# A change to a kernel

A Trainium2 kernel in raw Bass. Each change is traced through the code before it is run; then its result is given, and at the end why.

## The inputs

From the reference program:

~~~python
D_MODEL = 1024
BATCH = 1
SEQ = 128
DEPTH = 2
DEC_BATCH = 1
DEC_SEQ = 256
PAST_LEN = 128
GRID_W = 64
EPS = 1e-6
HEADS_A = 4
DK_A = 128
DV_A = 128
CONV_K = 5
CHUNK_A = 64
HEADS_B = 4
DK_B = 64
DV_B = 128
CHUNK_B = 64
HEADS_C = 8
KV_HEADS_C = 2
HEAD_DIM_C = 64
GROUP_C = HEADS_C // KV_HEADS_C
WINDOW = 128
Q_BLOCK = 128
ROPE_BASE = 10000.0
N_EXPERTS = 16
D_EXPERT = 512
EC_CAPACITY = 2
ADA_CHUNKS = 6
IN_SIZES = (
    HEADS_A * DK_A, HEADS_A * DK_A, HEADS_A * DV_A, HEADS_A * DV_A,
    HEADS_A, HEADS_A, HEADS_A, HEADS_A,
    HEADS_B * DK_B, HEADS_B * DK_B, HEADS_B * DV_B, HEADS_B * DV_B,
    HEADS_B, HEADS_B, HEADS_B, HEADS_B,
    HEADS_C * HEAD_DIM_C, KV_HEADS_C * HEAD_DIM_C, KV_HEADS_C * HEAD_DIM_C,
    D_MODEL, D_MODEL, D_MODEL,
)
N_IN = sum(IN_SIZES)
CONV_CH_A = 2 * HEADS_A * DK_A + HEADS_A * DV_A
kernel_name = "hybrid_diffusion_delta_mlstm_swa_ec_step"
~~~

The reference program's inputs, by name, type and shape:

~~~text
x_prompt: float32 [1, 128, 1024]
x_sample: float32 [1, 256, 1024]
cache_attn_k: float32 [1, 2, 128, 2, 64]
cache_attn_v: float32 [1, 2, 128, 2, 64]
state_delta: float32 [1, 2, 2, 4, 128, 128]
state_mlstm_c: float32 [1, 2, 2, 4, 64, 128]
state_mlstm_n: float32 [1, 2, 2, 4, 64]
state_mlstm_m: float32 [1, 2, 2, 4]
c: float32 [1, 1024]
c_ctx: float32 [1024]
ada_w: float32 [2, 1024, 6144]
ada_b: float32 [2, 6144]
norm1_g: float32 [2, 1024]
norm2_g: float32 [2, 1024]
w_in: float32 [2, 1024, 7456]
conv_qkv_a: float32 [2, 5, 1536]
delta_a_log: float32 [2, 2, 4]
delta_dt_bias: float32 [2, 2, 4]
delta_norm_g: float32 [2, 128]
mlstm_i_bias: float32 [2, 2, 4]
mlstm_f_bias: float32 [2, 2, 4]
mlstm_norm_g: float32 [2, 128]
attn_sink: float32 [2, 8]
w_branch_a: float32 [2, 512, 1024]
w_branch_b: float32 [2, 512, 1024]
w_branch_c: float32 [2, 512, 1024]
w_out: float32 [2, 1024, 1024]
w_router: float32 [2, 1024, 16]
w_expert_gate: float32 [2, 16, 1024, 512]
w_expert_up: float32 [2, 16, 1024, 512]
w_expert_down: float32 [2, 16, 512, 1024]
final_norm_g: float32 [1024]
~~~

## The kernel

This version passes the check below. Parts that the changes do not touch are left out, as marked.

~~~python
from contextlib import ExitStack
import concourse.bass as bass
from concourse import mybir
F32 = mybir.dt.float32
ALU = mybir.AluOpType
ACT = mybir.ActivationFunctionType
AX = mybir.AxisListType.X
D = 1024
KT = D // 128
SEQ, DSEQ, PAST = 128, 256, 128
N = SEQ + DSEQ
TILES = N // 128
GROUPS = ((0, 0, SEQ), (1, SEQ, N))
DEPTH = 2
EPS = 1e-6
# ... lines 16 to 48 left out
    def at(self, l, step):
        return l * self.per + self.base + self.number[step]
    def before(self, l):
        return l * self.per + self.base
    def mark(self, step):
        assert self.steps[self.made % self.per] == step, (self.steps[self.made % self.per], step)
        self.made += 1
        return self.sem
    def looped(self, turns, body):
        self.made += (turns - 1) * body
def const_columns():
# ... lines 60 to 65 left out
    tabs["ones"] = np.ones((128, 128))
# ... lines 67 to 100 left out
    where, cols, at = {}, [], 0
# ... lines 102 to 106 left out
def build_step(nc, args):
# ... lines 108 to 113 left out
    with ExitStack() as ctx:
# ... lines 115 to 118 left out
        PS = ctx.enter_context(nc.psum_tensor("PS", [128, 8, 512], F32))
# ... lines 120 to 132 left out
        arena = sb("arena", 22304)
# ... lines 134 to 139 left out
        def carve(base, at, *shape):
            n = 1
            for s in shape:
                n *= s
            assert at + n <= base.shape[1], (at, n)
            v = base[:, at:at + n]
            if len(shape) == 2:
                v = v.rearrange("p (a b) -> p a b", a=shape[0])
            if len(shape) == 3:
                v = v.rearrange("p (a b c) -> p a b c", a=shape[0], b=shape[1])
            if len(shape) == 4:
                v = v.rearrange("p (a b c d) -> p a b c d", a=shape[0], b=shape[1], c=shape[2])
            return v
        class Place:
            def __init__(self, base, at=0):
                self.base, self.at = base, at
            def __call__(self, *shape):
# ... lines 157 to 159 left out
                v = carve(self.base, self.at, *shape)
# ... lines 161 to 196 left out
        rden = P(H)
        ss4 = P(H)
        logit = P(TILES, NE)
        aff = P(TILES, NE)
        aff_x = P(TILES, NE)
        smx = P(TILES)
        rank = P(TILES, NE)
        rtmp = P(3, NE)
        w_rt = P(KT, NE)
        m_out = P(8)
        A = Place(arena)
        yT = [A(H, N) for _ in range(3)]
        phase0 = A.at
        A = Place(arena, phase0)
        qkvT = A(3 * H, N)
        pads_at = arena[:, A.at:A.at + 4 * PADW]
# ... lines 213 to 225 stand in the diff
        kb_tok = A(TILES, 256)
        v_aug = A(TILES, H, VA)
        ob_s = A(TILES, 512)
        hb_tok = A(TILES, H, 128)
        Cst = A(2, 2, 2, VA)
        T512 = [A(H, 128) for _ in range(8)]
        (G3, g3b, Rm, Em, Pm, PTm, hb_n, sq_b) = T512
        kw = A(H, DKB)
        QCw = A(H, VA)
        num = A(H, VA)
        A = Place(arena, phase0)
        qcT = A(4, N)
        kcT = A(N)
        kv_tok = A(TILES, 256)
        ck_tok = A(128)
# ... lines 241 to 247 left out
        mixT = carve(arena, arena.shape[1] - KT * N, KT, N)
        sig_a = carve(arena, arena.shape[1] - (KT + 1) * N, N)
        A = Place(arena, phase0 + KT * N)
# ... lines 251 to 253 left out
        A = Place(arena, 0)
# ... lines 255 to 260 left out
        rk = carve(arena, e0 + TILES * D + 2 * NE * 128, NE, 128)
        rk_tmp = carve(arena, e0 + TILES * D, NE, 128)
        rk_m = carve(arena, e0 + TILES * D + NE * 128, NE, 128)
        diag = carve(arena, 0, 2, NE, 128)
        ye = carve(arena, e0 + TILES * (D + 2 * NE * SLOT_E), 2, D)
        A = Place(arena, e0)
        silu_g = A(512)
        hid = A(2, 512)
        hidT = A(2, 4, ROWS)
        xs_e = A(2, KT, ROWS)
        x_tok = carve(arena, phase0, TILES, D)
        cond_rows = carve(arena, phase0 + TILES * D, 128)
        y_tok = x_tok
        rng = range
        steps = {
            "ring_used": [("block", i) for i in rng(LAYER_BLOCKS)],
            "pre_pe": ["rows", "x"], "pre_act": ["vec", "x"], "pre_dve": ["clear", "x"],
            "ada_pe": ["vec"] + [s for n in rng(3) for s in [("rows", n, b) for b in rng(4)] + [("tr", n)]],
            "ada_act": ["vec", "rate"] + [("rows", n, b) for n in rng(3) for b in rng(4)], "ada_dve": [("mod", n) for n in rng(3)],
# ... lines 280 to 289 stand in the diff
               + ([("row", b + 1), ("tok", b + 1)] if b + 1 < NB else []) + [("os", b, 0), ("ws", b, 1)]
               + ([("kk", b + 1)] if b + 1 < NB else []) + [("os", b, 1)]],
            "delta_act": [("er", 0), ("dec", 0)]
            + [s for b in rng(NB) for s in [("ltc", b)] + [("wc", b, i, h) for i in rng(5) for h in rng(2)]
               + [("atc", b), ("wtc", b)] + ([("er", b + 1), ("dec", b + 1)] if b + 1 < NB else [])],
            "delta_dve": [("g2", 0), ("d", 0), ("vk", 0), ("qk", 0), ("la", 0)]
            + [s for b in rng(NB) for s in [("x0", b)] + [("x", b, i, h) for i in rng(5) for h in rng(2)] + [("u", b)]
               + ([("g2", b + 1)] if b + 1 < NB else []) + [("vn", b, 0)] + ([("d", b + 1)] if b + 1 < NB else [])
               + [("s", b, 0), ("vn", b, 1)] + ([("vk", b + 1)] if b + 1 < NB else []) + [("s", b, 1)]
               + ([("qk", b + 1), ("la", b + 1)] if b + 1 < NB else [])],
            "delta_pool": [("m", b) for b in rng(NB)],
            "z_pe": [("z", j) for j in (0, 1, 2, 3)] + ["ss"], "z_act": [("z", j) for j in (0, 1, 2, 3)] + ["sq", "root"],
            "z_dve": ["root", ("y", 0)],
            "mp_pe": [("qk", j) for j in rng(4)] + [("kt", t) for t in rng(3)] + [("v", t) for t in rng(3)]
            + [("o", t) for t in rng(3)],
            "mp_act": [("qk", j) for j in rng(4)] + [("o", t) for t in rng(3)],
            "mp_dve": ["ones"] + [("kt", t) for t in rng(3)] + [("v", t) for t in rng(3)],
# ... lines 307 to 312 left out
            + ["root"] + [("yt", t) for t in rng(3)],
# ... lines 314 to 316 left out
            + ["ss"] + [("y", t) for t in rng(3)],
# ... lines 318 to 343 left out
            "ex_act": [(e, s) for e in rng(NE) for s in ("silu", "ht", "d")],
# ... lines 345 to 348 left out
        T = {name: Track(sem(name), s, base(name)) for name, s in steps.items()}
# ... lines 350 to 369 left out
        done = {name: T[name].sem for name in T}
        def at(name, l, step):
            return T[name].at(l, step)
        def at_block(l, eg, i, back=0):
            return at("ring_used", l, ("block", i)) - 3 * back + eg * (3 * E_UNROLL)
        def at_expert(name, l, eg, step, back=0):
# ... lines 376 to 518 left out
        def _(pe):
            mm = nc.tensor.matmul
            ident, ones = K("ident"), K("ones")
# ... lines 522 to 541 left out
            def column_sums(l, which):
                pe.wait_ge(done["nrm_act"], at("nrm_act", l, f"sq{which}"))
                for k in range(KT):
                    ins = mm(PS[:, 5, 0:N], ones, norm_sq[:, k, :], start=k == 0, stop=k == KT - 1)
                ins.then_inc(T["nrm_pe"].mark(f"ss{which}"), 1)
# ... lines 547 to 556 left out
            with pe.Fori(0, DEPTH) as l:
# ... lines 558 to 576 left out
                    ins.then_inc(T["ada_pe"].mark(("tr", n)), 1)
                for b in range(4):
                    blk = ada_block(blk, 0, b, b)
                ada_turn(0, 7)
                pe.wait_ge(done["nrm_act"], at("nrm_act", l, "h0"))
                for t in range(TILES):
                    for k in range(KT):
                        ins = mm(PS[:, 4, 32 * t:32 * t + 32], hT[:, k, 128 * t:128 * t + 128], w_small[:, k, :],
                                 start=k == 0, stop=k == KT - 1)
                ins.then_inc(T["gate_pe"].mark("proj"), 1)
                def conv_channels(blk, j):
                    if j % 4 == 0:
                        landed(l, blk)
                    if j >= 4:
                        pe.wait_ge(done["conv_act"], at("conv_act", l, ("pad", j - 4)))
                    channels(blk, j % 4, PS[:, j % 4, 0:N]).then_inc(T["conv_pe"].mark(("p", j)), 1)
# ... lines 593 to 598 stand in the diff
                for t in range(TILES):
                    for d in range(2):
                        mm(PS[:, 6, 16 * t + 8 * d:16 * t + 8 * d + 8], K(f"tri{d}"), g_lf[:, t, d, :], start=True, stop=True)
                gl = g_lf.rearrange("p t d h -> p (t d h)")
                for n, m in enumerate(("block", "half0", "half1")):
                    ins = mm(PS[:, 6, 48 + 48 * n:96 + 48 * n], K(m), gl, start=True, stop=True)
# ... lines 605 to 615 stand in the diff
                    pe.wait_ge(done["delta_dve"], at("delta_dve", l, ("g2", b)))
                    mm(PS[:, 0, :], ones, G2.rearrange("p h s -> p (h s)"), start=True, stop=True)\
                        .then_inc(T["delta_pe"].mark(("row", b)), 1)
                def delta_tok(b):
                    t = BATCHES[b][0]
                    tok = slice(128 * t, 128 * t + 128)
                    for h in range(H):
                        tr(PS[:, 1, 128 * h:128 * h + 128], qkvT[:, 4 + h, tok])
                        ins = tr(PS[:, 2, 128 * h:128 * h + 128], qkvT[:, 8 + h, tok])
                    ins.then_inc(T["delta_pe"].mark(("tok", b)), 1)
                def delta_kk(b):
                    t = BATCHES[b][0]
                    tok = slice(128 * t, 128 * t + 128)
                    for h in range(H):
                        mm(PS[:, 3, 128 * h:128 * h + 128], qkvT[:, 4 + h, tok], qkvT[:, 4 + h, tok], start=True, stop=True)
                        ins = mm(PS[:, 4, 128 * h:128 * h + 128], qkvT[:, h, tok], qkvT[:, 4 + h, tok], start=True, stop=True)
                    ins.then_inc(T["delta_pe"].mark(("kk", b)), 1)
                def z_channels(j, bank):
# ... lines 634 to 639 stand in the diff
                for b, (t, d, g) in enumerate(BATCHES):
                    more = b + 1 < NB
                    if b in EARLY_ADA:
                        blk = ada_block(blk, EARLY_ADA[b][0], 5, EARLY_ADA[b][1])
                        pe.wait_ge(done["ada_act"], at("ada_act", l, ("rows", *EARLY_ADA[b])))
                    if b in EARLY_Z:
                        z_channels(EARLY_Z[b], 5)
                        pe.wait_ge(done["z_act"], at("z_act", l, ("z", EARLY_Z[b])))
                    pe.wait_ge(done["delta_dve"], at("delta_dve", l, ("la", b)))
                    for h in range(H):
                        ins = tr(PS[:, 5, 128 * h:128 * h + 128], Lm[:, h, :])
                    ins.then_inc(T["delta_pe"].mark(("lt", b)), 1)
                    if b in ADA_TURN:
                        ada_turn(ADA_TURN[b], 4)
                    if b in LATE_ADA:
# ... lines 655 to 658 left out
                    for i in range(5):
                        for hf in range(2):
                            pe.wait_ge(done["delta_dve"], at("delta_dve", l, ("x0", b) if i == 0 else ("x", b, i - 1, hf)))
                            for n, h in enumerate(heads_of(hf)):
                                ins = mm(PS[:, 6 - hf, 128 * n:128 * n + 128], Mb[i][:, h, :], X[:, h, :], start=True, stop=True)
                            ins.then_inc(T["delta_pe"].mark(("w", b, i, hf)), 1)
                        for hf in range(2):
                            pe.wait_ge(done["delta_act"], at("delta_act", l, ("wc", b, i, hf)))
                            for n, h in enumerate(heads_of(hf)):
                                mm(PS[:, (7, 0)[hf], 128 * n:128 * n + 128], XT[:, h, :], Wm[:, h, :], start=True, stop=True)
                                ins = mm(PS[:, (7, 0)[hf], 256 + 128 * n:384 + 128 * n], Wm[:, h, :], XT[:, h, :],
# ... lines 670 to 675 left out
                    for h in range(H):
                        mm(PS[:, 1, 128 * h:128 * h + 128], XT[:, h, :], vb[:, h, :], start=True, stop=True)
                        ins = mm(PS[:, 2, 128 * h:128 * h + 128], kbg[:, h, :], XT[:, h, :], start=True, stop=True)
# ... lines 679 to 683 left out
                    for c in range(2):
# ... lines 685 to 697 left out
                        if more and c == 1:
                            if b in LATE_ADA:
                                pe.wait_ge(done["ada_act"], at("ada_act", l, ("rows", *LATE_ADA[b])))
                            if b in LATE_Z:
                                pe.wait_ge(done["z_act"], at("z_act", l, ("z", LATE_Z[b])))
                            if b in ADA_TURN:
                                pe.wait_ge(done["ada_dve"], at("ada_dve", l, ("mod", ADA_TURN[b])))
                            delta_kk(b + 1)
                        pe.wait_ge(done["delta_dve"], at("delta_dve", l, ("vn", b, c)))
                        for h in range(H):
                            mm(PS[:, 6, CH * h:CH * h + CH], S[:, h, :], qd[:, h, ch], start=True, stop=False)
                            mm(PS[:, 6, CH * h:CH * h + CH], vn[ch, h, :], aT[ch, h, ch], start=False, stop=True)
                        for h in range(H):
                            ins = mm(PS[:, 7, 128 * h:128 * h + 128], kd[ch, h, :], vn[ch, h, :], start=True, stop=True)
                        ins.then_inc(T["delta_pe"].mark(("os", b, c)), 1)
                z_channels(3, 4)
                pe.drain().then_inc(used(blk), 1)
                blk += 1
                pe.wait_ge(done["z_act"], at("z_act", l, "sq"))
# ... lines 717 to 727 stand in the diff
                    ins = tokens(blk, t, PS[:, 4 + t % 2, 0:256], 256, 512)
                    ins.then_inc(T["mp_pe"].mark(("kt", t)), 1)
                pe.drain().then_inc(used(blk), 1)
                blk += 1
                landed(l, blk)
                for t in range(TILES):
                    if t == 2:
                        pe.wait_ge(done["mp_dve"], at("mp_dve", l, ("v", 0)))
                    ins = tokens(blk, t, PS[:, 6 + t % 2, :])
                    ins.then_inc(T["mp_pe"].mark(("v", t)), 1)
                pe.drain().then_inc(used(blk), 1)
                blk += 1
                landed(l, blk)
                pe.wait_ge(done["mp_act"], at("mp_act", l, ("qk", 3)))
                for t in range(TILES):
# ... lines 743 to 764 left out
                def mlstm_row(b):
                    pe.wait_ge(done["ml_dve"], at("ml_dve", l, ("g3", b)))
                    mm(PS[:, 0, :], ones, G3.rearrange("p h s -> p (h s)"), start=True, stop=True)\
# ... lines 768 to 949 left out
                for t in range(TILES):
                    pe.wait_ge(done["rt_dve"], at("rt_dve", l, ("diag", t)))
                    for n in range(4):
                        ins = mm(PS[:, 4 * (t % 2) + n, :], ones, diag[:, t % 2, 4 * n:4 * n + 4, :].rearrange("p e s -> p (e s)"),
# ... lines 954 to 962 left out
                        ins.then_inc(T["rt_pe"].mark(("ht", t, u)), 1)
                pe.wait_ge(done["rt_dve"], at("rt_dve", l, "sel"))
                pe.wait_ge(done["rt_act"], at("rt_act", l, ("ht", 2, 1)))
                for j in range(NE // 2):
                    if j >= 2:
                        pe.wait_ge(done["rt_dve"], at("rt_dve", l, ("sg", j - 2)))
                    for t in range(TILES):
                        ins = tr(PS[:, j % 2, 128 * t:128 * t + 128], selG[:, t, 2 * j:2 * j + 2, :].rearrange("p e s -> p (e s)"))
                    ins.then_inc(T["rt_pe"].mark(("sg", j)), 1)
                for k in range(KT):
                    if k >= 2:
                        pe.wait_ge(done["rt_dve"], at("rt_dve", l, ("xs", k - 2)))
                    for t in (1, 2):
                        mm(PS[:, 2 + k % 2, :], h_tok[:, t, 128 * k:128 * k + 128], sel[:, t, :, 0:CAP_S],
                           start=t == 1, stop=t == 2)
# ... lines 978 to 985 stand in the diff
                           selGT[:, ds(eg * (E_UNROLL // 2) + p, 1), :].rearrange("p a n -> p (a n)"),
                           start=True, stop=True).then_inc(T["exc_pe"].mark((p, k)), 1)
                base_blk = blk
                with pe.Fori(0, NE // E_UNROLL) as eg:
                    pe.wait_ge(done["rt_dve"], at("rt_dve", l, ("xs", KT - 1)))
                    pe.wait_ge(done["rt_pool"], at("rt_pool", l, "clear"))
                    for u in range(E_UNROLL):
                        gu = base_blk + 3 * u
                        pe.wait_ge(done["ex_pool"], at_expert("ex_pool", l, eg, (u, "xs")))
                        landed(l, gu, eg * E_UNROLL)
                        landed(l, gu + 1, eg * E_UNROLL)
                        for k in range(KT):
                            for n in range(2):
                                ins = mm(PS[64 * n:64 * n + ROWS, u % 2, :],
                                         xs_e[:, u % 2, k, :],
                                         block_view(gu + n)[:, k, :], start=k == 0, stop=k == KT - 1)
                                if k == KT - 1:
                                    ins.then_inc(used(gu + n), 1)
# ... lines 1004 to 1015 stand in the diff
                        pe.wait_ge(done["ex_act"], at_expert("ex_act", l, eg, (u, "d"), 2))
                        for f in range(4):
                            for n in range(2):
                                ins = mm(PS[64 * n:64 * n + ROWS, 4 + u % 2, :], hidT[:, u % 2, f, :],
                                         block_view(gu + 2, 4)[:, f, 512 * n:512 * n + 512], start=f == 0, stop=f == 3)
                        ins.then_inc(used(gu + 2), 1)
                    pe.wait_ge(done["ex_act"], at_expert("ex_act", l, eg, (E_UNROLL - 1, "d")))
                    pe.wait_ge(done["ex_dve"], at_expert("ex_dve", l, eg, (E_UNROLL - 1, "d")))
                    combine(eg, 1)
                T["ring_used"].looped(NE // E_UNROLL, 3 * E_UNROLL)
                T["ex_pe"].looped(NE // E_UNROLL, E_UNROLL)
                T["exc_pe"].looped(NE // E_UNROLL, E_UNROLL // 2 * KT)
            pe.wait_ge(final_dve, 1)
            for k in range(KT):
                ins = mm(PS[:, 5, 0:N], ones, norm_sq[:, k, :], start=k == 0, stop=k == KT - 1)
# ... lines 1031 to 1038 left out
        def _(act):
# ... lines 1040 to 1051 left out
            def norm(l, which, sh, a):
# ... lines 1053 to 1057 left out
                f(norm_sq, xT, ACT.Square).then_inc(T["nrm_act"].mark(f"sq{which}"), 1)
                act.wait_ge(done["nrm_pe"], at("nrm_pe", l, f"ss{which}"))
                f(rstd[:, :], PS[:, 5, 0:N], ACT.Sqrt, bias=EPS, scale=1.0 / D).then_inc(T["nrm_act"].mark(f"sqrt{which}"), 1)
# ... lines 1061 to 1065 left out
                for k in range(KT):
                    for g, a0, a1 in GROUPS:
                        n = 2 * (KT * which + k) + g
                        ins = f(hT[:, k, a0:a1], hT[:, k, a0:a1], ACT.Identity, bias=mod[:, sh + k, g:g + 1],
                                scale=affine[:, n:n + 1])
# ... lines 1071 to 1079 left out
            with act.Fori(0, DEPTH) as l:
# ... lines 1081 to 1085 left out
                act.wait_ge(done["gate_dve"], at("gate_dve", l, "biased"))
                f(gates[:, :, 0:8], gates[:, :, 0:8], ACT.Exp, scale=-1.0)
                f(soft, soft, ACT.Exp, scale=-1.0)
                act.drain().then_inc(T["gate_act"].mark("exp"), 1)
                f(soft, soft, ACT.Ln, bias=1.0).then_inc(T["gate_act"].mark("ln"), 1)
                act.wait_ge(done["gate_dve"], at("gate_dve", l, "args"))
                f(e_cum, cum[:, :, :, 0:H], ACT.Exp)
                for c in range(2):
                    f(e_chunk[:, c], chunk_tot[:, c, :, :, 0:H], ACT.Exp)
                f(kd_f, kd_f, ACT.Exp).then_inc(T["gate_act"].mark("ecum"), 1)
                for j in range(13):
                    if j < 12:
                        act.wait_ge(done["conv_pe"], at("conv_pe", l, ("p", j)))
                        if j >= 4:
                            act.wait_ge(done["conv_dve"], at("conv_dve", l, ("conv", j - 4)))
                        copy(pads[:, j % 4, 2:2 + SEQ], PS[:, j % 4, 0:SEQ])
                        copy(pads[:, j % 4, 6 + SEQ:6 + N], PS[:, j % 4, SEQ:N]).then_inc(T["conv_act"].mark(("pad", j)), 1)
                    if j:
                        act.wait_ge(done["conv_dve"], at("conv_dve", l, ("conv", j - 1)))
# ... lines 1105 to 1124 stand in the diff
                    f(flat(dec), flat(dec), ACT.Exp, scale=-1.0).then_inc(T["delta_act"].mark(("dec", b)), 1)
                def z_out(j, bank):
                    act.wait_ge(done["z_pe"], at("z_pe", l, ("z", j)))
                    f(silu_z[:, j, :], PS[:, bank, 0:N], ACT.Silu).then_inc(T["z_act"].mark(("z", j)), 1)
                delta_decay(0)
                for b in range(NB):
                    if b in EARLY_ADA:
                        ada_out(*EARLY_ADA[b], 5)
                    if b in EARLY_Z:
                        z_out(EARLY_Z[b], 5)
                    act.wait_ge(done["delta_pe"], at("delta_pe", l, ("lt", b)))
                    copy(flat(LT), PS[:, 5, :]).then_inc(T["delta_act"].mark(("ltc", b)), 1)
                    if b in LATE_ADA:
                        ada_out(*LATE_ADA[b], 3)
                    if b in LATE_Z:
# ... lines 1140 to 1142 left out
                            act.wait_ge(done["delta_pe"], at("delta_pe", l, ("w", b, i, hf)))
                            copy(flat(Wm)[:, 256 * hf:256 * hf + 256], PS[:, 6 - hf, 0:256])\
                                .then_inc(T["delta_act"].mark(("wc", b, i, hf)), 1)
                    act.wait_ge(done["delta_pe"], at("delta_pe", l, ("at", b)))
                    copy(flat(aT), PS[:, 5, :]).then_inc(T["delta_act"].mark(("atc", b)), 1)
                    act.wait_ge(done["delta_pe"], at("delta_pe", l, ("uw", b)))
                    copy(flat(wT), PS[:, 2, :]).then_inc(T["delta_act"].mark(("wtc", b)), 1)
                    if b + 1 < NB:
                        delta_decay(b + 1)
                z_out(3, 4)
                act.wait_ge(done["delta_dve"], at("delta_dve", l, ("s", NB - 1, 1)))
                f(qkvT[:, 4:8, :], yT[0], ACT.Square).then_inc(T["z_act"].mark("sq"), 1)
                act.wait_ge(done["z_pe"], at("z_pe", l, "ss"))
                f(qkvT[:, 4:8, :], PS[:, 4:8, 0:N], ACT.Sqrt, bias=EPS, scale=1.0 / 128).then_inc(T["z_act"].mark("root"), 1)
                for j in range(4):
# ... lines 1158 to 1163 stand in the diff
                def mlstm_exps(b):
                    act.wait_ge(done["ml_dve"], at("ml_dve", l, ("args", b)))
                    f(exps_b[:, b % 2], args_b, ACT.Exp).then_inc(T["ml_act"].mark(("ex", b)), 1)
                    f(flat(Em), flat(Em), ACT.Exp).then_inc(T["ml_act"].mark(("E", b)), 1)
                def gate_of_a(c):
                    act.wait_ge(done["ma_pe"], at("ma_pe", l, ("g", c)))
                    f(sig_a, PS[:, 7, 0:N], ACT.Sigmoid).then_inc(T["ma_act"].mark(("sig", c)), 1)
                mlstm_exps(0)
                gate_of_a(0)
                for b in range(NB):
                    act.wait_ge(done["ml_pe"], at("ml_pe", l, ("pt", b)))
                    copy(flat(PTm), PS[:, 2, :]).then_inc(T["ml_act"].mark(("ptc", b)), 1)
                    if b + 1 < NB:
                        mlstm_exps(b + 1)
                    gate_of_a(b + 1)
                gate_of_a(KT - 1)
                act.wait_ge(done["ml_dve"], at("ml_dve", l, "ss"))
                f(stab[:, 0:12], stab[:, 0:12], ACT.Sqrt, bias=EPS, scale=1.0 / 128).then_inc(T["ml_act"].mark("root"), 1)
# ... lines 1182 to 1185 left out
                for j in range(4):
                    act.wait_ge(done["ap_pe"], at("ap_pe", l, ("q", j)))
                    f(qcT[:, j, :], PS[:, j, 0:N], ACT.Copy, scale=DC ** -0.5).then_inc(T["ap_act"].mark(("q", j)), 1)
# ... lines 1189 to 1192 left out
                def exponentials(u):
                    keys = SEQ if u // 2 == 0 else PAST + DSEQ
                    act.wait_ge(done["at_dve"], at("at_dve", l, ("mx", u)))
                    for j in range(4):
                        f(prob[:, u % 2, j, 0:keys], prob[:, u % 2, j, 0:keys], ACT.Exp, bias=nmax[:, u % 2, j:j + 1],
# ... lines 1198 to 1231 left out
                with act.Fori(0, NE // E_UNROLL) as eg:
                    act.wait_ge(done["rt_pool"], at("rt_pool", l, "clear"))
                    for u in range(E_UNROLL):
                        gu = PLAIN_BLOCKS + 3 * u
                        act.wait_ge(done["ring_used"], at_block(l, eg, gu + 1))
                        f(silu_g[64:64 + ROWS], PS[0:ROWS, u % 2, :], ACT.Silu).then_inc(T["ex_act"].mark((u, "silu")), 1)
# ... lines 1238 to 1245 left out
            f(rstd[:, :], PS[:, 5, 0:N], ACT.Sqrt, bias=EPS, scale=1.0 / D).then_inc(final_act, 1)
# ... lines 1247 to 1252 left out
        def _(v):
            V = nc.vector
            TT, TS, STT, RED = V.tensor_tensor, V.tensor_scalar, V.scalar_tensor_tensor, V.tensor_reduce
# ... lines 1256 to 1258 left out
            def norm(l, which):
                v.wait_ge(done["nrm_act"], at("nrm_act", l, f"sqrt{which}"))
                V.reciprocal(rstd[:, :], rstd[:, :]).then_inc(T["nrm_dve"].mark(f"rstd{which}"), 1)
# ... lines 1262 to 1264 left out
            V.memset(ada_rows[:, :], 0.0)
            V.memset(bias_b[:, 0:8], 0.0).then_inc(T["pre_dve"].mark("clear"), 1)
            v.wait_ge(T["pre_pe"].sem, T["pre_pe"].at(0, "x"))
            V.tensor_copy(xT[:, 4:8, :], PS[:, 4:8, 0:N]).then_inc(T["pre_dve"].mark("x"), 1)
            v.wait_ge(T["pre_act"].sem, T["pre_act"].at(0, "x"))
            v.drain()
            with v.Fori(0, DEPTH) as l:
                V.memset(pads, 0.0)
# ... lines 1273 to 1293 left out
                STT(soft, gates, -1.0, gates, ALU.mult, ALU.max).then_inc(T["gate_dve"].mark("biased"), 1)
# ... lines 1295 to 1303 left out
                V.reciprocal(beta, beta)
# ... lines 1305 to 1307 left out
                ins.then_inc(T["gate_dve"].mark("lf"), 1)
                v.wait_ge(done["gate_pe"], at("gate_pe", l, "cum"))
                V.tensor_copy(cum.rearrange("p t d h -> p (t d h)"), PS[:, 6, 0:48])
                V.tensor_copy(tot.rearrange("p t d h -> p (t d h)"), PS[:, 6, 48:96])
                V.tensor_copy(chunk_tot.rearrange("p c t d h -> p (c t d h)"), PS[:, 6, 96:192])
                v.drain()
                TT(kd_f, tot[:, :, :, 0:H], cum[:, :, :, 0:H], ALU.subtract)
                TT(rcol, gates[:, :, 16:24].rearrange("p t (d h) -> p t d h", d=2), cum[:, :, :, H:2 * H], ALU.subtract)\
                    .then_inc(T["gate_dve"].mark("args"), 1)
                v.wait_ge(done["gate_act"], at("gate_act", l, "ecum"))
                TT(kbg_f, beta.rearrange("p t (d h) -> p t d h", d=2), e_cum, ALU.mult)\
                    .then_inc(T["gate_dve"].mark("done"), 1)
                for j in range(12):
                    v.wait_ge(done["conv_act"], at("conv_act", l, ("pad", j)))
                    if j >= 2:
                        v.wait_ge(done["conv_act"], at("conv_act", l, ("silu", j - 2)))
                    o = acc[:, j % 2, :]
                    for k in range(CONV_K):
                        x = pads[:, j % 4, k:k + PADW - 4]
                        n = 64 + 12 * k + j
                        if k == 0:
                            ins = TS(o, x, vecT[:, n:n + 1], None, ALU.mult)
                        else:
                            ins = STT(o, x, vecT[:, n:n + 1], o, ALU.mult, ALU.add)
# ... lines 1332 to 1342 stand in the diff
                    TT(G2, over(K(f"tri{d}"), 1, H), over(g_lf[:, t, d, 0:H], 2, 128), ALU.mult).then_inc(D_.mark(("g2", b)), 1)
                def delta_d(b):
                    t, d, g = BATCHES[b]
                    v.wait_ge(done["delta_pe"], at("delta_pe", l, ("row", b)))
                    for h in range(H):
                        ins = TS(dec[:, h, :], PS[:, 0, 128 * h:128 * h + 128], cum[:, t, d, h:h + 1], 0.0, ALU.subtract, ALU.max)
                    ins.then_inc(D_.mark(("d", b)), 1)
                def delta_vk(b):
                    t, d, g = BATCHES[b]
                    v.wait_ge(done["delta_pe"], at("delta_pe", l, ("tok", b)))
                    TT(vb, heads(2), over(beta[:, t, 4 * d:4 * d + 4], 2, 128), ALU.mult)
                    TT(kbg, heads(1), over(kbg_f[:, t, d, :], 2, 128), ALU.mult).then_inc(D_.mark(("vk", b)), 1)
                def delta_la(b):
                    t, d, g = BATCHES[b]
                    tok = slice(128 * t, 128 * t + 128)
                    v.wait_ge(done["delta_act"], at("delta_act", l, ("er", b)))
                    TT(qd, qkvT[:, 0:4, tok], er, ALU.mult)
# ... lines 1360 to 1369 left out
                for d in range(2):
                    V.memset(states[:, 0, d], 0.0)
# ... lines 1372 to 1375 left out
                for b, (t, d, g) in enumerate(BATCHES):
                    more = b + 1 < NB
                    v.drain()
                    TT(X, Lm, over(K(f"lev{d}_1"), 1, H), ALU.mult)
                    v.wait_ge(done["delta_act"], at("delta_act", l, ("ltc", b)))
                    TT(XT, LT, over(K(f"lev{1 - d}_1"), 1, H), ALU.mult)
                    v.drain()
                    TT(X, over(K("ident"), 1, H), X, ALU.subtract)
                    TT(XT, over(K("ident"), 1, H), XT, ALU.subtract).then_inc(D_.mark(("x0", b)), 1)
                    for i in range(5):
                        for hf in range(2):
# ... lines 1387 to 1390 left out
                            TT(X[:, two], X[:, two], y[:, 0], ALU.subtract)
                            TT(XT[:, two], XT[:, two], y[:, 1], ALU.subtract).then_inc(D_.mark(("x", b, i, hf)), 1)
                    v.wait_ge(done["delta_pe"], at("delta_pe", l, ("uw", b)))
                    V.tensor_copy(flat(uv), PS[:, 1, :]).then_inc(D_.mark(("u", b)), 1)
# ... lines 1395 to 1401 left out
                    for c in range(2):
# ... lines 1403 to 1415 left out
                        if d == 0:
                            V.tensor_copy(o, po)
# ... lines 1418 to 1423 left out
                v.wait_ge(done["z_act"], at("z_act", l, "root"))
                V.reciprocal(qkvT[:, 4:8, :], qkvT[:, 4:8, :]).then_inc(T["z_dve"].mark("root"), 1)
                TS(yT[0], yT[0], vecT[:, 124:125], None, ALU.mult)
                v.drain()
                TT(yT[0], yT[0], qkvT[:, 4:8, :], ALU.mult)
                v.drain()
                TT(yT[0], yT[0], silu_z, ALU.mult).then_inc(T["z_dve"].mark(("y", 0)), 1)
                v.drain()
                V.memset(v_aug[:, :, :, 128:129], 1.0)
                V.memset(m_state[:, 0], 0.0)
                v.wait_ge(done["delta_pe"], at("delta_pe", l, ("os", NB - 1, 1)))
                v.wait_ge(stored, 16 * 2 + l * (16 * STORES))
                V.memset(Cst[:, 0], 0.0).then_inc(T["mp_dve"].mark("ones"), 1)
# ... lines 1437 to 1439 left out
                for t in range(TILES):
                    v.wait_ge(done["mp_pe"], at("mp_pe", l, ("v", t)))
                    V.tensor_copy(v_aug[:, t, :, 0:128], heads(6 + t % 2)).then_inc(T["mp_dve"].mark(("v", t)), 1)
# ... lines 1443 to 1450 left out
                def front(b):
# ... lines 1452 to 1468 left out
                    for c, mp, mq in ((c0, m0, mm0), (c1, m1, mm1)):
                        ch = slice(CH * c, CH * c + CH)
                        V.tensor_copy(mprev[ch], mp[ch])
                        if c == c1:
                            v.drain()
                        V.tensor_copy(mmx[ch], mq[ch])
# ... lines 1475 to 1492 left out
                for b, (t, d, g) in enumerate(BATCHES):
# ... lines 1494 to 1502 left out
                    for q in range(2):
                        r_ = slice(64 * q, 64 * q + 64)
                        ins = V.tensor_copy(wp[r_], exps[r_, 3:5, :].rearrange("p c (j q) -> p q c j", q=2)[:, q])
# ... lines 1506 to 1535 left out
                    V.reciprocal(rden, rden)
# ... lines 1537 to 1550 left out
                v.drain().then_inc(T["ml_dve"].mark("ss"), 1)
                product_of_a(KT - 1)
                v.wait_ge(done["ml_act"], at("ml_act", l, "root"))
                V.reciprocal(stab[:, 0:12], stab[:, 0:12])
# ... lines 1555 to 1563 left out
                for t in range(TILES):
                    v.wait_ge(done["ap_pe"], at("ap_pe", l, ("kv", t)))
                    V.tensor_copy(kv_tok[:, t, :], PS[:, 5 + t, 0:256]).then_inc(T["ap_dve"].mark(("kv", t)), 1)
# ... lines 1567 to 1575 left out
                def attend_out(u):
# ... lines 1577 to 1581 left out
                    V.reciprocal(r, r)
# ... lines 1583 to 1588 left out
                def maxima(u):
# ... lines 1590 to 1593 left out
                    if t == 0:
                        V.tensor_copy(pr, PS[:, 0:4, 0:keys])
# ... lines 1596 to 1638 left out
                V.reciprocal(smx, smx)
# ... lines 1640 to 1647 left out
                V.tensor_copy(aff_x, PS[:, 7, 64:64 + TILES * NE].rearrange("p (t e) -> p t e", e=NE))\
# ... lines 1649 to 1651 left out
                for t in range(TILES):
# ... lines 1653 to 1664 left out
                    else:
# ... lines 1666 to 1672 left out
                        if t == 1:
                            V.tensor_copy(rank[:, 1, :], rtmp[:, 0, :])
                        else:
                            TT(rank[:, 2, :], rtmp[:, 0, :], rtmp[:, 2, :], ALU.add)
                            TT(rank[:, 1, :], rank[:, 1, :], rtmp[:, 1, :], ALU.add)
                    v.drain()
                    v.drain().then_inc(T["rt_dve"].mark(("rank", t)), 1)
                    if t == 0:
                        own_column(2)
                for t in range(TILES):
                    TT(sel[:, t], over(K("slot_s" if t else "slot_p"), 1, NE), over(rank[:, t, :], 2, SLOT_E), ALU.is_equal)
                v.drain()
                TT(selG.rearrange("p t e s -> p (t e) s"), sel.rearrange("p t e s -> p (t e) s"),
                   over(aff.rearrange("p t e -> p (t e)"), 2, SLOT_E), ALU.mult).then_inc(T["rt_dve"].mark("sel"), 1)
                for j in range(NE // 2):
                    v.wait_ge(done["rt_pe"], at("rt_pe", l, ("sg", j)))
                    V.tensor_copy(selGT[:, j, :], PS[:, j % 2, 0:N]).then_inc(T["rt_dve"].mark(("sg", j)), 1)
                for k in range(KT):
                    v.wait_ge(done["rt_pe"], at("rt_pe", l, ("xs", k)))
# ... lines 1692 to 1699 stand in the diff
                                      ALU.mult, ALU.add)
                        ins.then_inc(T["exc_dve"].mark((p, k)), 1)
                with v.Fori(0, NE // E_UNROLL) as eg:
                    v.wait_ge(done["rt_pool"], at("rt_pool", l, "clear"))
                    for u in range(E_UNROLL):
                        gu = PLAIN_BLOCKS + 3 * u
# ... lines 1706 to 1713 stand in the diff
                    combine(eg, 1)
                    v.drain()
                T["ex_dve"].looped(NE // E_UNROLL, 2 * E_UNROLL)
                T["exc_dve"].looped(NE // E_UNROLL, E_UNROLL // 2 * KT)
                v.drain()
            TT(norm_sq, xT, xT, ALU.mult).then_inc(final_dve, 1)
            v.wait_ge(final_act, 1)
            V.reciprocal(rstd[:, :], rstd[:, :])
            v.drain()
            TT(hT, xT, over(rstd[:, :], 1, KT), ALU.mult)
            v.drain()
            for k in range(KT):
                ins = TS(hT[:, k, :], hT[:, k, :], fin_g[:, k:k + 1], None, ALU.mult)
            ins.then_inc(final_dve, 1)
_INS = ["x_prompt", "x_sample", "cache_attn_k", "cache_attn_v", "state_delta", "state_mlstm_c", "state_mlstm_n",
# ... lines 1729 to 1753 left out
~~~

## The check

Each version is built for the chip and then run in the instruction-level simulator with its race detector on. The run must end, and the outputs must be finite and agree with the reference within bounds. A version can fail by a data race, a semaphore race, a deadlock, NaN or inf, wrong values, a read of memory that it has not written, or a refusal by the build. The simulator fills memory that was never written with NaN and refuses most reads of bytes that still belong to an earlier tile.

## Change 1, to the kernel above

~~~diff
--- before.py
+++ after.py
@@ -213,13 +213,13 @@
         pads = A(4, PADW)
         acc = A(2, PADW - 4)
         states = A(2, 2, H, 128)
+        nrm = carve(arena, A.at, 2, 512)
         S512 = [A(H, 128) for _ in range(15)]
         (G2, dec, dinc, dstr, vb, kbg, kd, Lm, LT, av, aT, X, XT, Wm, qd) = S512
         A = Place(arena, phase0 - 2 * H * N)
         Mb = [A(H, 128) for _ in range(5)]
         er = A(H, 128)
         uv, wT, vn, Sd = Mb[0:4]
-        nrm = acc
         silu_z = carve(pads_at, 0, H, N)
         A = Place(arena, phase0)
         qkbT = A(4, N)
@@ -280,10 +280,10 @@
             "nrm_pe": ["ss0", "ss1"], "nrm_act": ["sq0", "sqrt0", "h0", "sq1", "sqrt1", "h1"],
             "nrm_dve": ["rstd0", "xn0", "rstd1", "xn1"],
             "gate_pe": ["proj", "cum"], "gate_act": ["exp", "ln", "ecum"], "gate_dve": ["biased", "lf", "args", "done"],
-            "conv_pe": [("p", j) for j in rng(12)] + [("ss", j) for j in rng(8)],
-            "conv_act": [s for j in rng(13) for s in ([("pad", j)] if j < 12 else []) + ([("silu", j - 1)] if j else [])]
-            + [("sq", j) for j in rng(8)] + [("root", j) for j in rng(8)],
-            "conv_dve": [("conv", j) for j in rng(12)] + [("unit", j) for j in rng(8)],
+            "conv_pe": [s for j in rng(12) for s in [("p", j)] + [("ss", j - 4)] * (j >= 4)],
+            "conv_act": [s for j in rng(13) for s in [("pad", j)] * (j < 12) + [("silu", j - 1)] * (j > 0)
+                         + [("sq", j - 3)] * (3 <= j < 11) + [("root", j - 4)] * (4 <= j < 12)],
+            "conv_dve": [s for j in rng(12) for s in [("conv", j)] + [("unit", j - 4)] * (j >= 4)],
             "delta_pe": [("row", 0), ("tok", 0), ("kk", 0)]
             + [s for b in rng(NB) for s in [("lt", b)]
                + [(x, b, i, h) for i in rng(5) for x in "wy" for h in rng(2)] + [("at", b), ("uw", b), ("ws", b, 0)]
@@ -593,6 +593,12 @@
                     if j % 4 == 3:
                         pe.drain().then_inc(used(blk), 1)
                     return blk + (j % 4 == 3)
+                def squared_length(j):
+                    pe.wait_ge(done["conv_act"], at("conv_act", l, ("sq", j)))
+                    if j >= 4:
+                        pe.wait_ge(done["conv_act"], at("conv_act", l, ("root", j - 4)))
+                    mm(PS[:, 4 + j % 4, 0:N], ones, (X if j % 2 else XT).rearrange("p h s -> p (h s)")[:, 0:N],
+                       start=True, stop=True).then_inc(T["conv_pe"].mark(("ss", j)), 1)
                 for j in range(3):
                     blk = conv_channels(blk, j)
                 pe.wait_ge(done["gate_dve"], at("gate_dve", l, "lf"))
@@ -605,11 +611,10 @@
                 ins.then_inc(T["gate_pe"].mark("cum"), 1)
                 for j in range(3, 12):
                     blk = conv_channels(blk, j)
-                pe.wait_ge(done["gate_dve"], at("gate_dve", l, "done"))
-                for j in range(8):
-                    pe.wait_ge(done["conv_act"], at("conv_act", l, ("sq", j)))
-                    mm(PS[:, j, 0:N], ones, (X if j % 2 else XT).rearrange("p h s -> p (h s)")[:, 0:N],
-                       start=True, stop=True).then_inc(T["conv_pe"].mark(("ss", j)), 1)
+                    if j == 4:
+                        pe.wait_ge(done["gate_dve"], at("gate_dve", l, "done"))
+                    if j >= 4:
+                        squared_length(j - 4)
                 def heads_of(h):
                     return (2 * h, 2 * h + 1)
                 def delta_row(b):
@@ -634,6 +639,7 @@
                     landed(l, blk)
                     channels(blk, j, PS[:, bank, 0:N]).then_inc(T["z_pe"].mark(("z", j)), 1)
                 pe.wait_ge(done["conv_dve"], at("conv_dve", l, ("unit", 7)))
+                pe.wait_ge(done["conv_act"], at("conv_act", l, ("silu", 11)))
                 delta_row(0)
                 delta_tok(0)
                 delta_kk(0)
@@ -717,11 +723,11 @@
                 for h in range(H):
                     ins = mm(PS[:, 4 + h, 0:N], ones, qkvT[:, 4 + h, :], start=True, stop=True)
                 ins.then_inc(T["z_pe"].mark("ss"), 1)
-                pe.wait_ge(done["z_dve"], at("z_dve", l, ("y", 0)))
                 landed(l, blk)
                 for j in range(4):
                     ins = channels(blk, j, PS[:, j, 0:N])
                     ins.then_inc(T["mp_pe"].mark(("qk", j)), 1)
+                pe.wait_ge(done["z_act"], at("z_act", l, "root"))
                 for t in range(TILES):
                     if t == 2:
                         pe.wait_ge(done["mp_dve"], at("mp_dve", l, ("kt", 0)))
@@ -978,8 +984,8 @@
                     ins = mm(PS[:, 4 + k % 2, 0:NE * CAP_P], h_tok[:, 0, 128 * k:128 * k + 128], sel[:, 0, :, CAP_S:ROWS],
                              start=True, stop=True)
                     ins.then_inc(T["rt_pe"].mark(("xs", k)), 1)
-                def combine(eg, p):
-                    for k in range(KT):
+                def combine(eg, p, blocks=range(KT)):
+                    for k in blocks:
                         pe.wait_ge(done["exc_dve"], at_pair("exc_dve", l, eg, p, k) - 2)
                         pe.sem_inc(apart["pe"], 1)
                         mm(PS[:, 6 + k % 2, 0:N], ye[:, p, 128 * k:128 * k + 128],
@@ -1004,12 +1010,15 @@
                         if u == 2:
                             pe.wait_ge(done["ex_act"], at_expert("ex_act", l, eg, (1, "d")))
                             pe.wait_ge(done["ex_dve"], at_expert("ex_dve", l, eg, (1, "d")))
-                            combine(eg, 0)
+                        if u >= 2:
+                            combine(eg, 0, range(4 * u - 8, 4 * u - 6))
                         pe.wait_ge(done["ex_dve"], at_expert("ex_dve", l, eg, (u, "hid")))
                         pe.sem_inc(apart["pe"], 1)
                         for f in range(4):
                             ins = tr(PS[:, 2 + u % 2, ROWS * f:ROWS * f + ROWS], hid[0:ROWS, u % 2, 128 * f:128 * f + 128], ROWS)
                         ins.then_inc(T["ex_pe"].mark((u, "t")), 1)
+                        if u >= 2:
+                            combine(eg, 0, range(4 * u - 6, 4 * u - 4))
                         landed(l, gu + 2, eg * E_UNROLL)
                         pe.wait_ge(done["ex_act"], at_expert("ex_act", l, eg, (u, "ht")))
                         pe.wait_ge(done["ex_dve"], at_expert("ex_dve", l, eg, (u, "d"), 2))
@@ -1105,20 +1114,21 @@
                         f(qkvT[:, j - 1, 0:SEQ], acc[:, (j - 1) % 2, 0:SEQ], ACT.Silu)
                         f(qkvT[:, j - 1, SEQ:N], acc[:, (j - 1) % 2, SEQ + 4:N + 4], ACT.Silu)\
                             .then_inc(T["conv_act"].mark(("silu", j - 1)), 1)
-                act.drain()
-                for j in range(8):
-                    if j >= 2:
-                        act.wait_ge(done["conv_pe"], at("conv_pe", l, ("ss", j - 2)))
-                    f((X if j % 2 else XT).rearrange("p h s -> p (h s)")[:, 0:N], qkvT[:, j, :], ACT.Square)\
-                        .then_inc(T["conv_act"].mark(("sq", j)), 1)
-                for j in range(8):
-                    act.wait_ge(done["conv_pe"], at("conv_pe", l, ("ss", j)))
-                    if j == 0:
-                        act.wait_ge(done["conv_dve"], at("conv_dve", l, ("conv", 11)))
-                    if j >= 2:
-                        act.wait_ge(done["conv_dve"], at("conv_dve", l, ("unit", j - 2)))
-                    s = 128.0 if j < 4 else 1.0
-                    f(nrm[:, j % 2, 0:N], PS[:, j, 0:N], ACT.Sqrt, bias=EPS * s, scale=s).then_inc(T["conv_act"].mark(("root", j)), 1)
+                    act.drain()
+                    if 3 <= j < 11:
+                        i = j - 3
+                        if i >= 2:
+                            act.wait_ge(done["conv_pe"], at("conv_pe", l, ("ss", i - 2)))
+                        f((X if i % 2 else XT).rearrange("p h s -> p (h s)")[:, 0:N], qkvT[:, i, :], ACT.Square)\
+                            .then_inc(T["conv_act"].mark(("sq", i)), 1)
+                    if 4 <= j < 12:
+                        i = j - 4
+                        act.wait_ge(done["conv_pe"], at("conv_pe", l, ("ss", i)))
+                        if i >= 2:
+                            act.wait_ge(done["conv_dve"], at("conv_dve", l, ("unit", i - 2)))
+                        s = 128.0 if i < 4 else 1.0
+                        f(nrm[:, i % 2, 0:N], PS[:, 4 + i % 4, 0:N], ACT.Sqrt, bias=EPS * s, scale=s)\
+                            .then_inc(T["conv_act"].mark(("root", i)), 1)
                 def delta_decay(b):
                     act.wait_ge(done["delta_dve"], at("delta_dve", l, ("d", b)))
                     f(flat(er), PS[:, 0, :], ACT.Exp).then_inc(T["delta_act"].mark(("er", b)), 1)
@@ -1158,6 +1168,7 @@
                     act.wait_ge(done["mp_pe"], at("mp_pe", l, ("qk", j)))
                     f(qkbT[:, j, :], PS[:, j, 0:N], ACT.Copy, scale=1.0 if j < 2 else DKB ** -0.5)\
                         .then_inc(T["mp_act"].mark(("qk", j)), 1)
+                act.wait_ge(done["z_dve"], at("z_dve", l, ("y", 0)))
                 for t in range(TILES):
                     act.wait_ge(done["mp_pe"], at("mp_pe", l, ("o", t)))
                     f(ob_s[:, t, :], PS[:, t, :], ACT.Sigmoid).then_inc(T["mp_act"].mark(("o", t)), 1)
@@ -1332,11 +1343,12 @@
                         if k < CONV_K - 1:
                             v.drain()
                     ins.then_inc(T["conv_dve"].mark(("conv", j)), 1)
-                for j in range(8):
-                    v.wait_ge(done["conv_act"], at("conv_act", l, ("root", j)))
-                    V.reciprocal(nrm[:, j % 2, 0:N], nrm[:, j % 2, 0:N])
-                    v.drain()
-                    TT(qkvT[:, j, :], qkvT[:, j, :], nrm[:, j % 2, 0:N], ALU.mult).then_inc(T["conv_dve"].mark(("unit", j)), 1)
+                    if j >= 4:
+                        i = j - 4
+                        v.wait_ge(done["conv_act"], at("conv_act", l, ("root", i)))
+                        V.reciprocal(nrm[:, i % 2, 0:N], nrm[:, i % 2, 0:N])
+                        v.drain()
+                        TT(qkvT[:, i, :], qkvT[:, i, :], nrm[:, i % 2, 0:N], ALU.mult).then_inc(T["conv_dve"].mark(("unit", i)), 1)
                 D_ = T["delta_dve"]
                 def delta_g2(b):
                     t, d, g = BATCHES[b]
@@ -1692,8 +1704,8 @@
                     V.tensor_copy(xsT[:, k, :, 0:CAP_S], PS[:, 2 + k % 2, :].rearrange("p (e r) -> p e r", e=NE))
                     V.tensor_copy(xsT[:, k, :, CAP_S:ROWS], PS[:, 4 + k % 2, 0:NE * CAP_P].rearrange("p (e r) -> p e r", e=NE))\
                         .then_inc(T["rt_dve"].mark(("xs", k)), 1)
-                def combine(eg, p):
-                    for k in range(KT):
+                def combine(eg, p, blocks=range(KT)):
+                    for k in blocks:
                         v.wait_ge(done["exc_pe"], at_pair("exc_pe", l, eg, p, k))
                         for g, a0, a1 in GROUPS:
                             ins = STT(xT[:, k, a0:a1], PS[:, 6 + k % 2, a0:a1], mod[:, 40 + k, g:g + 1], xT[:, k, a0:a1],
@@ -1706,8 +1718,8 @@
                         v.wait_ge(done["ex_act"], at_expert("ex_act", l, eg, (u, "silu")))
                         TT(hid[0:ROWS, u % 2, :], silu_g[64:64 + ROWS], PS[64:64 + ROWS, u % 2, :], ALU.mult)\
                             .then_inc(T["ex_dve"].mark((u, "hid")), 1)
-                        if u == 2:
-                            combine(eg, 0)
+                        if u >= 2:
+                            combine(eg, 0, range(4 * u - 8, 4 * u - 4))
                         v.wait_ge(done["ring_used"], at_block(l, eg, gu + 2))
                         o = SLOT_E * (u % 2)
                         V.tensor_copy(ye[o:o + ROWS, u // 2, 512:1024], PS[64:64 + ROWS, 4 + u % 2, :]).then_inc(T["ex_dve"].mark((u, "d")), 1)
~~~

### Trace

1. Hunks in order.
 - `nrm` moves from `acc` to `carve(arena, A.at, 2, 512)`, over the first two S512 tiles.
 - The step lists of `conv_pe`, `conv_act` and `conv_dve` are interleaved.
 - PE gains `squared_length(j)`, which writes bank `4 + j % 4` from X or XT. The `gate_dve` "done" wait moves to j == 4. A wait on ("silu", 11) is added before `delta_row(0)`.
 - PE loses its `z_dve` ("y", 0) wait before the mLSTM projections and gains a `z_act` "root" wait after the qk channels.
 - PE `combine` takes blocks and is split in four over u = 2, 3.
 - ACT runs sq and root inside the conv loop. ACT waits for ("y", 0) before the `ob_s` sigmoids.
 - DVE runs unit inside the conv loop. DVE `combine` is split in two.

2. Do the step lists match the issue order?
 - ACT at j=3 marks pad3, silu2, sq0. At j=4 it marks pad4, silu3, sq1, root0. At j=10 it marks pad10, silu9, sq7, root6. At j=11 it marks pad11, silu10, root7. At j=12 it marks silu11. The list gives sq for 3 ≤ j < 11 and root for 4 ≤ j < 12, the same.
 - PE marks p4, ss0, ..., p11, ss7. DVE marks conv4, unit0, ..., conv11, unit7. Both match, so the assert in `mark` holds and each `at` value names the intended instruction.

3. Can the conv pipeline block itself?
 - Start: p0 to p2, then the gate cum, then p3 and p4. p4 needs pad0. ACT enters its conv loop after "ecum", which needs "args", which needs "cum"; PE has issued that before p3. At j=4 PE waits for "done", which DVE marks before its conv loop, then for sq0 (ACT j=3).
 - ACT j=4: pad4 needs p4 and conv0; silu3 needs conv3; root0 needs ss0, which needs only sq0. DVE marks conv4 before waiting for root0.
 - ACT j=5: silu4 needs conv4, already marked ahead of unit0. sq2 needs ss0, and root1 needs ss1, which follows p5 and sq1.
 - Middle, j=8: PE p8 needs pad4; ss4 needs sq4 (ACT j=7) and root0. ACT root4 needs ss4 and unit2 (DVE j=6).
 - End: ss7 needs sq7 (ACT j=10) and root3. root7 at j=11 needs unit5 (DVE j=9). silu11 needs conv11, marked before DVE waits for root7. Every wait points backward, so there is no cycle.

4. Banks in that stretch.
 - p uses banks 0-3, guarded by pad(j-4). ss0 first writes bank 4, which held the gate projection; ss2 writes bank 6, which held cum. DVE copies cum before "args", and "done" is later, so the moved wait covers both.
 - Bank 5 held the norm sum and bank 7 the first modulation transpose. The "h0" wait precedes all of this; h0 comes after `rstd` is made and uses `mod`.
 - ss4 to ss7 reuse banks 4-7 behind root(j-4), the reader of the same bank. Closed.

5. Buffers in that stretch.
 - sq i writes XT for even i and X for odd i, after ss(i-2), the last reader. It reads `qkvT[:, i]`, written by silu i at trip i+1, with `act.drain()` between.
 - unit i rewrites `qkvT[:, i]` after root i, which implies ss i and so sq i.
 - root i writes `nrm[:, i % 2]` after unit(i-2) has read it. Only 0:N is touched.
 - Inside a unit, the reciprocal and the multiply are split by `v.drain()`. This is needed, since the Trainium skill on VectorE says its DRAIN does not make a same-engine read-after-write safe.
 - `acc` is no longer shared, so the dropped ("conv", 11) wait before root0 protected nothing that remains.

6. Does `nrm` collide with G2 and dec? nrm[0] covers G2 and nrm[1] covers dec, 512 columns each. The printed delta code writes them on DVE. G2 was last read as nrm[0] by unit6, and unit7 puts a reciprocal and a drain between. dec is written after ("row", 0), for which PE waits on unit7. No root is outstanding, because unit7 implies root7. X and XT are rewritten by DVE at b=0 after root7, which implies ss6 and ss7. The exact place of `delta_g2(0)` is left out; its steps follow the conv steps in the design. In the earlier layer this region is spent before the final combine, on which the next norm depends.

7. Entry to delta. unit7 no longer implies silu11, and `delta_tok` reads `qkvT[:, 8 + h]`, up to row 11. The added ("silu", 11) wait supplies it. Banks 0-3 were last read by pad8 to pad11, before root7 or silu11. Bank 4 was last read by root4. Closed.

8. Without the ("y", 0) wait, may PE write banks 0-3?
 - PE has waited for `z_act` "sq", and ACT waited for ("s", NB-1, 1) before it. That is DVE's last delta step; wtc and the late z reads precede sq on ACT.
 - ACT then writes `qkbT`, phase0 to phase0+1536. `qkvT[:, 4:8]`, still needed for the z norm, starts at phase0+1536, so they are disjoint.
 - `kb_tok` and `v_aug` overlie qkvT[4:], but DVE writes them after its own y product and a drain.
 - `ob_s` starts beyond phase0+3840 and reaches past phase0+4608, where `silu_z` lies. ACT writes it, and the added ACT wait on ("y", 0) guards exactly this.

9. kt writes banks 4 and 5, v writes 6 and 7, and the z root read banks 4-7. The added "root" wait stands before kt. o returns to banks 0-2 behind ("qk", 3). Could PE now read yT[0] too early? Its waits for ("kt", 0) and ("v", 0) at t == 2 imply DVE is past y0. ACT's root needs only "ss", issued earlier, so no cycle arises.

10. Split combine.
 - u=2: PE does k=0,1, then transposes after hid(2), then k=2,3. DVE after hid(2) does k=0 to 3. k=2 waits for DVE k=0, whose matmul is issued already.
 - u=3: PE does k=4,5, then after hid(3) k=6,7; DVE does 4 to 7 after hid(3). DVE waits for `ring_used` gu+2 only afterward, and PE reaches that after its pieces.
 - Marks stay 0 to 7 and each pair keeps its count. Banks 6 and 7 alternate behind the -2 wait.
 - ye[:, 0] is read through u=3, while u=2,3 write ye[:, 1]. The next turn's writes follow `ring_used`, later on PE. xT accumulates in the same order.

11. Weighing. No fault was found. The riskiest new access is `ob_s` over `silu_z`, now that PE runs ahead; `act.wait_ge(done["z_dve"], at("z_dve", l, ("y", 0)))` closes it. Next is the read of qkvT row 11, closed by the silu 11 wait. The left-out placement of `delta_g2(0)` leaves a small doubt. The forecast is a pass.

Verdict before the run: it passes the check (chance of passing: 92 in 100).

### Result

The version passed the check.

## Why change 1 passed

A near version failed with a data race:

~~~text
RaceCondition: Single-core race (core 0)
READ(arena) without proper synchronization with prior op WRITE(arena) which is Activation instruction #109, but this READ is only synchronized with Activation instructions through #108.
Prior Instruction I-5146 : ACT Activation wait:S[conv_dve]>=R[Activation_tmp_5130] out=[dt.float32@arena_set+8832:[[22304, 128], [1, 128]]] in=[dt.float32@arena_set+11172:[[22304, 128], [1, 128]], 0, 1, 0] func=ActivationFunctionType.Silu 
[cut]
~~~

From that version to this one:

~~~diff
--- before.py
+++ after.py
@@ -640,4 +640,5 @@
                     channels(blk, j, PS[:, bank, 0:N]).then_inc(T["z_pe"].mark(("z", j)), 1)
                 pe.wait_ge(done["conv_dve"], at("conv_dve", l, ("unit", 7)))
+                pe.wait_ge(done["conv_act"], at("conv_act", l, ("silu", 11)))
                 delta_row(0)
                 delta_tok(0)
~~~

The easiest place to break was the entry to the delta phase. In the kernel before the change, every root followed `act.drain()` and all twelve silus. PE's wait on ("unit", 7) therefore also covered ("silu", 11). Now root 7 is issued at ACT trip 11 and silu 11 at trip 12, so unit 7 can finish while `qkvT[:, 11]` is unwritten. `delta_tok(0)` transposes `qkvT[:, 8 + h, tok]`, whose h = 3 is row 11. The added `pe.wait_ge(done["conv_act"], at("conv_act", l, ("silu", 11)))` orders that read.

The near version differs only by that line. Its message names a Silu writing at 8832. With `phase0` = 3·4·384 = 4608, row 11 starts at 4608 + 11·384 = 8832, and 128 columns is the `0:SEQ` part, written by the first of the two Silus of that row. The READ is synchronized only through #108, one Activation instruction before the Silu #109, which fits unit 7 carrying ACT only up to root 7. The reading instruction is cut from the message; likely it is a PE transpose of `delta_tok(0)`. The rule comes from the message and the code: a wait does not cover another engine's work that its producer had not itself been ordered behind.

On a chip. No chip run of this version is shown, and a pass in the simulator leaves that open.

The trace in hindsight. The forecast was right. Step 7 decided it: it notes that unit7 "no longer implies silu11" and names the added wait, exactly what the near run shows missing. Step 6 left the place of `delta_g2(0)` open, on left-out lines; the checked run reported no race there. Steps 6 and 8 also lean on unprinted delta and `z` lines, and the run found no fault in them. The overlap that step 8 guards recounts: counted from `phase0`, `ob_s` begins after 1536 + 768 + `v_aug` and runs past 4608, where `silu_z` starts. What happens without the ("y", 0) wait on ACT is not run.

To carry over. When a loop is interleaved so that a late stage no longer trails every earlier one, list what each downstream wait used to cover through it, and check that buffer rows outside the late stage (here rows 8 to 11, which get no unit step) still have a wait of their own.
